# A change to a kernel

A Trainium2 kernel in Tile. Each change is traced through the code before it is run; then its result is given, and at the end why.

## The inputs

From the reference program:

~~~python
D_MODEL = 1024
BATCH = 1
SEQ = 2048
DEPTH = 1
HEAD_DIM = 64
SSM_WIDTH = 3 * D_MODEL // 8
FFT_WIDTH = D_MODEL // 4
ATT_WIDTH = D_MODEL - SSM_WIDTH - FFT_WIDTH
SSM_GROUP = 16
SSM_GROUPS = SSM_WIDTH // SSM_GROUP
SSM_STATE = 64
FFT_HEADS = FFT_WIDTH // HEAD_DIM
N_Q_HEADS = ATT_WIDTH // HEAD_DIM
N_KV_HEADS = 2
GQA_GROUP = N_Q_HEADS // N_KV_HEADS
KV_WIDTH = N_KV_HEADS * HEAD_DIM
IN_WIDTH = SSM_WIDTH + FFT_WIDTH + ATT_WIDTH + 2 * KV_WIDTH
WINDOW = 128
BLOCK = 128
KV_SPAN = 3 * BLOCK
D_FF = ((8 * D_MODEL // 3 + 255) // 256) * 256
DT_MIN = 1e-3
DT_MAX = 1e-1
RMS_EPS = 1e-6
NEG_INF = -1e30
kernel_name = 'hybrid_s5_fnet_swa_convffn_encoder'
_drawn_inputs = setup_inputs
def setup_inputs(seed: int = 0) -> dict:
    key = jax.random.key(seed)
    ks = iter(jax.random.split(key, 32))
    nrm = lambda shape, scale: scale * jax.random.normal(next(ks), shape, jnp.float32)
    L, D, G, P = DEPTH, D_MODEL, SSM_GROUPS, SSM_STATE
    lam_im_base = jnp.pi * jnp.arange(P, dtype=jnp.float32)
    return {
        'x': nrm((BATCH, SEQ, D), 1.0),
        'c': nrm((BATCH, D), 1.0),
        'w_ada': nrm((L, D, 6 * D), 0.5 * D ** -0.5),
        'b_ada': nrm((L, 6 * D), 0.01),
        'g_pre_mix': 1.0 + nrm((L, D), 0.05),
        'g_post_mix': 1.0 + nrm((L, D), 0.05),
        'g_pre_ffn': 1.0 + nrm((L, D), 0.05),
        'g_post_ffn': 1.0 + nrm((L, D), 0.05),
        'w_in': nrm((L, D, IN_WIDTH), D ** -0.5),
        'lam_re': -0.5 + nrm((L, 2, G, P), 0.01),
        'lam_im': lam_im_base + nrm((L, 2, G, P), 0.01),
        'log_dt': jax.random.uniform(next(ks), (L, 2, G), jnp.float32,
                                     minval=math.log(DT_MIN), maxval=math.log(DT_MAX)),
        'b_re': nrm((L, 2, G, P, SSM_GROUP), (2 * SSM_GROUP) ** -0.5),
        'b_im': nrm((L, 2, G, P, SSM_GROUP), (2 * SSM_GROUP) ** -0.5),
        'c_re': nrm((L, G, SSM_GROUP, P), (2 * P) ** -0.5),
        'c_im': nrm((L, G, SSM_GROUP, P), (2 * P) ** -0.5),
        'd_skip': nrm((L, SSM_WIDTH), 1.0),
        'w_glu': nrm((L, SSM_WIDTH, SSM_WIDTH), SSM_WIDTH ** -0.5),
        'w_fft': nrm((L, FFT_HEADS, HEAD_DIM, HEAD_DIM), HEAD_DIM ** -0.5),
        'sink': nrm((L, N_Q_HEADS), 1.0),
        'w_out': nrm((L, D, D), D ** -0.5),
        'w_up': nrm((L, D, 2 * D_FF), D ** -0.5),
        'conv_w': nrm((L, 3, 2 * D_FF), 3 ** -0.5),
        'conv_b': nrm((L, 2 * D_FF), 0.01),
        'w_down': nrm((L, D_FF, D), D_FF ** -0.5),
    }
def setup_inputs(seed=0):
    import zlib
    import numpy as np
    out = dict(_drawn_inputs(seed))
    spreads = {}
    factors = {'b_ada': 3.643,
     'g_post_ffn': 2.819,
     'lam_re': 64.0,
     'log_dt': 24.76,
     'b_re': 22.984,
     'b_im': 23.968,
     'conv_b': 8.0,
     'lam_im': 8.0,
     'c_re': 8.0,
     'c_im': 8.0}
    for name, (base, spread) in spreads.items():
        noise = np.random.default_rng([zlib.crc32(name.encode()), seed]).standard_normal(out[name].shape)
        drawn = base * np.exp(spread * noise) if base else spread * noise
        out[name] = __import__('jax').numpy.asarray(drawn.astype(out[name].dtype))
    for name, factor in factors.items():
        out[name] = (out[name] * factor).astype(out[name].dtype)
    return out
~~~

## The kernel

This version passes the check below. Parts that the changes do not touch are left out, as marked.

~~~python
import math
from contextlib import ExitStack
import numpy as np
import concourse.bass as bass
import concourse.tile as tile
from concourse import mybir
F32 = mybir.dt.float32
F16 = mybir.dt.float16
I32 = mybir.dt.int32
AF = mybir.ActivationFunctionType
ALU = mybir.AluOpType
X = mybir.AxisListType.X
P = 128
T = 2048
KD = 8
NFF = 22
UB = 1028
SW = 256.0
SA = 16.0
ISC = 1.0 / (SW * SA)
DELTA = 8e-6
# ... lines 22 to 25 left out
TP1 = 6.28125
TP2 = 1.9340515136718750e-3
TP3 = float(2 * math.pi - 6.28125 - 1.9340515136718750e-3)
PI_SAFE = 3.1415925
SIN_C = [(-1.0) ** k / math.factorial(2 * k + 1) for k in range(6, 0, -1)]
# ... lines 31 to 39 stand in the diff
    def set(self, t, val=None):
        self.t, self.val, self.done = t, val, True
class Sem:
    def __init__(self, n):
        self.free = [0.0] * n
    def give(self, t, n=1):
        self.free += [t] * n
        self.free.sort()
class Sched:
    def __init__(self):
        self.clk = {}
        self.procs = []
        self.fresh = []
# ... lines 53 to 59 stand in the diff
            try:
                r = p[2].send(val)
            except StopIteration:
                return False
            p[3] = r
            if r[0] == "w":
                if r[1].done:
                    val = r[1].t
                    continue
            elif r[0] == "acq":
                sem, n = r[1], r[2]
                if len(sem.free) >= n + (r[3] if len(r) > 3 else 0):
                    got, sem.free = sem.free[:n], sem.free[n:]
                    val = got[-1]
                    continue
            return True
    def run(self):
        while True:
            moved = True
            while moved:
# ... lines 80 to 86 left out
                for p in list(self.procs):
                    r = p[3]
                    if r[0] == "w" and r[1].done:
                        val = r[1].t
                    elif r[0] == "acq" and len(r[1].free) >= r[2] + (r[3] if len(r) > 3 else 0):
                        n = r[2]
                        val = r[1].free[n - 1]
# ... lines 94 to 102 left out
            for p in self.procs:
                r = p[3]
                if r[0] in ("w", "acq"):
                    continue
                st = max(self.clk.get(r[0], 0.0), r[2])
                if best is None or st < best[0] - 1e-9:
                    best = (st, p)
            assert best is not None, ("emission is stuck", [(p[1], p[2].__qualname__, p[3]) for p in self.procs])
# ... lines 111 to 116 stand in the diff
    n = 1
    for d in ap.shape[1:]:
        n *= d
    return n
class Builder:
# ... lines 122 to 125 left out
    NORM_SLACK = 2.0
# ... lines 127 to 130 left out
    def __init__(self, tc, ctx, A, O):
        self.tc, self.nc, self.A, self.O = tc, tc.nc, A, O
        nc = self.nc
        self.V, self.S, self.G, self.PE, self.SP = nc.vector, nc.scalar, nc.gpsimd, nc.tensor, nc.sync
        self.n = 0
        self.cpool = ctx.enter_context(tc.tile_pool(name="cst", bufs=1))
        self.pool = ctx.enter_context(tc.tile_pool(name="main", bufs=1))
# ... lines 138 to 143 stand in the diff
        return f"{s}_{self.n}"
    def u(self, shape, dt=F32):
        full = UB * 4 // (2 if dt == F16 else 4)
        cnt = int(np.prod(shape))
        assert cnt <= full, (shape, dt)
        t = self.pool.tile([P, full], dt, tag="u", name=self.nm("u"), bufs=self.UNITS)
        return self.shape(t[:, :cnt], shape)
# ... lines 151 to 158 left out
    def const(self, shape, dt=F32, name="c"):
        return self.cpool.tile(list(shape), dt, name=self.nm(name))
    def dt(self, shape, dt):
        return self.dram.tile(list(shape), dt, name=self.nm("d"))
    def dma(self, t, out, in_, rows=None):
        nbytes = out.shape[0] * cols(out) * (2 if out.dtype == F16 else 4)
        t = yield ("Q", max(0.5, nbytes / 340e3), t)
        self.SP.dma_start(out, in_)
        return t + 2.0
    def act(self, t, out, in_, func, **kw):
        t = yield ("A", 0.2 + 0.00084 * cols(out), t)
        self.S.activation(out, in_, func, **kw)
        return t + self.LAT
    def tt(self, t, out, a, b, op, eng="V"):
        t = yield (eng, 0.07 + (0.00105 if eng == "V" else 0.0022) * cols(out), t)
        (self.V if eng == "V" else self.G).tensor_tensor(out, a, b, op)
        return t + self.LAT
    def ts(self, t, out, a, s1, s2, op0, op1=None, eng="V"):
        t = yield (eng, 0.12 + (0.0008 if eng == "V" else 0.001) * cols(out), t)
        e = self.V if eng == "V" else self.G
        if op1 is None:
            e.tensor_scalar(out, a, s1, s2, op0)
        else:
            e.tensor_scalar(out, a, s1, s2, op0, op1)
        return t + self.LAT
    def stt(self, t, out, a, s, b, op0, op1):
        t = yield ("V", 0.13 + 0.00105 * cols(out), t)
        self.V.scalar_tensor_tensor(out, a, s, b, op0, op1)
        return t + self.LAT
# ... lines 188 to 199 left out
    def mm(self, t, ops):
        c = 0.0
        for o, a, b, _, _ in ops:
            n = cols(o)
            c += max(0.426, 0.001676 * n) if a.dtype == F32 else max(0.056, 0.000422 * n)
        t = yield ("PE", c, t)
        for o, a, b, st, sp in ops:
            self.PE.matmul(o, a, b, start=st, stop=sp)
        return t + self.LAT if sp else t
    def mm3(self, t, out, w, rhs, first=True, last=True):
        (wh, wl), (rh, rl) = w, rhs
        return self.mm(t, [(out, wh, rh, first, False), (out, wl, rh, False, False), (out, wh, rl, False, last)])
    def wstream(self, items, q, lead, raw):
        for (src, n), f in zip(items, q):
            t = yield ("acq", lead, 1)
            tr = yield ("acq", raw, 1)
            wf = self.u([n, P])
            w = self.u([2, n, P], F16)
            t = yield from self.dma(max(t, tr), wf, src.rearrange("p (k m) -> p k m", k=n))
            t = yield from self.act(t, w[:, HI], wf, AF.Copy, scale=SW)
            t = yield from self.stt(t, w[:, LO], wf, SW, w[:, HI], ALU.mult, ALU.subtract)
            raw.give(t)
            f.set(t, w)
    def weights(self, items, lead, raw=2, prio=0):
        q = [Fut() for _ in items]
# ... lines 225 to 234 stand in the diff
        self.bank["m"].give(t)
        t = yield from self.stt(t, r, s, 1.5, r, ALU.add, ALU.mult)
        return t
    def mod_scale(self, slots):
        A = self.A
        self.a1 = self.const([P, 8])
        g16, b1 = self.const([P, 8]), self.const([P, 8])
        one, row = self.const([1, 1]), self.const([1, 512])
# ... lines 243 to 245 left out
        t0 = yield from self.ts(t, b1, self.bada[:, 8:16], 1.0, None, ALU.add)
        for h in range(2):
            o = slice(4 * h, 4 * h + 4)
            ws = []
            for q in range(4):
                ta = yield ("acq", slots, 1)
                w = self.u([2, 512])
                ta = yield from self.dma(ta, w, A["w_ada0"][h, q].rearrange("p (a b) -> p a b", a=2))
# ... lines 254 to 269 left out
    def mod_shift(self, slots):
        A = self.A
        self.s1, mod = self.const([P, 8]), self.const([P, 8])
# ... lines 273 to 275 left out
        for k in range(8):
# ... lines 277 to 287 left out
            ta = yield ("w", self.f_a1[k // 4])
            self.f_as[k].set(max(t, ta))
    def setup(self):
        A = self.A
        self.ones, self.ccol = self.const([P, P]), self.const([P, 8])
        self.bada, self.gains = self.const([P, 48]), self.const([P, 4, 8])
        yield from self.mset(0, self.ones, 1.0 / 1024)
        t = yield from self.dma(0, self.ccol, A["c_col"])
        t = yield from self.dma(0, self.bada, A["b_ada"])
        t = yield from self.dma(0, self.gains, A["gains"])
        self.f_cst.set(t)
        self.par, self.sgn = self.const([P, 3, 48]), self.const([P, 1])
        t = yield from self.dma(0, self.par, A["s5par"])
        t = yield from self.dma(0, self.sgn, A["sgn"])
        self.f_par.set(t)
# ... lines 303 to 309 stand in the diff
            t = yield ("V", 1.2, t)
            V.tensor_tensor_reduce(out=w, in0=w, in1=self.crep, op0=ALU.mult, op1=ALU.add, scale=1.0, scalar=0.0,
# ... lines 312 to 318 stand in the diff
        t = yield from self.tt(t1, self.a2, self.a2, self.gains[:, 2], ALU.mult)
        self.f_modr.set(t)
    def affine_split(self, t, x, r, a, b, hi, lo):
        t = yield from self.stt(t, x, x, a, r, ALU.mult, ALU.mult)
        t = yield from self.act(t, hi, x, AF.Identity, bias=b)
        t = yield from self.stt(t, lo, x, b, hi, ALU.add, ALU.subtract)
        return t
    def affine_split2(self, t, x, r, a, b, hi, lo):
        t = yield from self.tt(t, x, x, r, ALU.mult, eng="G")
        t = yield from self.act(t, hi, x, AF.Identity, scale=a, bias=b)
# ... lines 329 to 331 left out
    def norm_x(self, c, slots):
        t0 = yield ("acq", slots, 1)
# ... lines 334 to 336 left out
        for q in range(4):
            x = self.u([2, 512])
            tx.append((yield from self.dma(t0, x, self.A["x"][:, 2 * q:2 * q + 2, c * 512:(c + 1) * 512])))
            xs.append(x)
        sq, ts_ = [], []
        for q in range(4):
            sq.append(self.u([2, 512]))
            t = yield from self.act(tx[q], sq[q], xs[q], AF.Square)
            if q % 2:
                ts_.append((yield from self.tt(t, sq[q - 1], sq[q - 1], sq[q], ALU.add, eng="G" if c and q == 1 else "V")))
        acc = sq[0]
# ... lines 348 to 354 stand in the diff
                ta = yield ("w", self.f_as[k])
                ta = yield from (self.affine_split2 if k % 2 else self.affine_split)(
                    max(tr, ta), xs[q][:, k % 2], rt[:, 0], self.a1[:, k:k + 1], self.s1[:, k:k + 1],
# ... lines 358 to 372 stand in the diff
                                AF.Copy, scale=ISC)
        self.bank["s"].give(t)
        if c % 2 == 1:
            k0 = (c // 2) * 128
            for g in range(8):
                t1 = yield from self.dma(t, self.ud[:, m * 8 + g, k0:k0 + 128].rearrange("(t c) k -> c t k", c=16),
                                         us[16 * g:16 * g + 16])
            if c == 3:
                done.set(t1)
    def ustream(self):
        wq, lead = self.weights([(self.A["w_in"][m], 8) for m in range(3)], 3, 1)
        self.ud = self.dt([P, 24, 256], F32)
        self.f_ud = [Fut() for _ in range(3)]
# ... lines 386 to 389 left out
        for c in range(4):
            if c % 2 == 0:
                us = [self.u([8, P]) for _ in range(3)]
            if c == 0:
                tb = yield ("acq", self.bank["s"], 3)
                pss = [self.ps("s") for _ in range(3)]
                for k in range(8):
                    th = yield ("w", self.f_h[k][0])
# ... lines 398 to 406 left out
    def zstream(self):
        A = self.A
# ... lines 409 to 411 left out
        wq = dict(zip(order[:7], wall))
# ... lines 413 to 416 left out
        for i in range(0, 16, 4):
# ... lines 418 to 420 left out
            for j in range(4):
                o = ps[:, j * P:(j + 1) * P]
                tk = slice(j * P, (j + 1) * P)
                for k in range(8):
                    th = yield ("w", self.f_h[k][i // 4])
# ... lines 426 to 432 left out
        st, fs = [self.u([T], F16) for _ in range(2)], [Fut() for _ in range(4)]
        for c in range(4):
            ps, t = yield from self.ztile(wq[5].val, wq[5].t, c)
            sl = slice(c * 512, (c + 1) * 512)
# ... lines 437 to 439 left out
        for m in range(3):
            t = yield from self.q_tile(m, wq[6 + m], 0)
            lead.give(t)
        for m in (3, 4):
            yield ("w", wq[m])
            w = wq[m].val
            st = [self.u([1024]) for _ in range(2)]
            fs = [Fut() for _ in range(4)]
            for c in range(4):
                ps, t = yield from self.ztile(w, wq[m].t, c)
                self.sc.spawn(self.f_evac(t, ps, st[c // 2][:, (c % 2) * 512:(c % 2) * 512 + 512], fs[c]))
            lead.give(t)
# ... lines 452 to 467 stand in the diff
    def hl_evac(self, t, ps, hi, lo, sc, done, tag="z"):
        t = yield from self.act(t, hi, ps, AF.Copy, scale=sc)
        t = yield from self.stt(t, lo, ps, sc, hi, ALU.mult, ALU.subtract)
        self.bank[tag].give(t)
        done.set(t)
    def store2(self, fs, src, dst, done):
        for f in fs:
            yield ("w", f)
        t = max(f.t for f in fs)
        for s, d in zip(src, dst):
            t1 = yield from self.dma(t, d, s)
# ... lines 479 to 512 left out
    def s5_consts(self):
        A = self.A
        M, ADD, SUB = ALU.mult, ALU.add, ALU.subtract
# ... lines 516 to 525 left out
        par = self.par
        are, aim, ldt = (par[:, i] for i in range(3))
        rr, mag, rs, rc, x0, x1, x2 = (sm[:, i] for i in range(7))
        dt, nr, qr, qi, inv, t0, t1 = (sn[:, i] for i in range(7))
        tw = sn[:, 7:11]
        PR, PI = self.pw[:, 0], self.pw[:, 1]
# ... lines 532 to 558 left out
        for i, tc_, ts_, eng in ((1, t1c, t1s, "V"), (2, t2c, t2s, "G")):
# ... lines 560 to 586 left out
        for dst, src in ((braw, A["b"][0]), (bswp, A["b"][1]), (cc[:, 0], A["cc"][0]), (cc[:, 1], A["cc"][1]),
                         (self.ident, A["ident"]), (self.perm, A["perm"]), (self.id16, A["ident"][0:16, 0:16]),
                         (self.dsk, A["d_skip"])):
# ... lines 590 to 607 left out
        for ts_ in (t1s, t2s):
# ... lines 609 to 612 left out
        self.yd = self.dt([P, 24, 256], F32)
        self.f_s5c.set(t)
    def phasors(self, t, tc_, ts_, i, rc, rs, mag, tw8, eng, done):
        M = ALU.mult
# ... lines 617 to 627 left out
    def s5_prep(self, slots):
        V, S, PE = self.V, self.S, self.PE
        t0 = yield ("w", self.f_s5c)
        for b in range(12):
# ... lines 632 to 634 left out
            PR, PI = self.pw[:, 0], self.pw[:, 1]
# ... lines 636 to 705 left out
    def s5_chain(self):
# ... lines 707 to 711 left out
        M, ADD, SUB = ALU.mult, ALU.add, ALU.subtract
        while True:
# ... lines 714 to 721 left out
            XA, XB = self.ps("s"), self.ps("s")
# ... lines 723 to 783 left out
        fe, fo, d = self.u([2, 1028], F16), self.u([2, 1028], F16), self.u([1025])
        t1 = yield from self.tt(t, d[:, 1:1024], lo_[:, 1:1024], rev, ALU.subtract)
        yield from self.mset(t, d[:, 0:1], 0.0)
        t = yield from self.tt(t1, lo_[:, 1:1024], lo_[:, 1:1024], rev, ALU.add)
        for src, dst, tt_ in ((d[:, :1024], fo, t1), (lo_, fe, t)):
# ... lines 789 to 793 left out
    def fft_w(self):
        A = self.A
        wf = self.const([P, 2, 64])
# ... lines 797 to 825 left out
    def fft_chan(self, m, ab, fab, done):
# ... lines 827 to 829 left out
        t0 = max(self.f_cw.t, self.f_fold[m].t)
        fe, fo = self.f_fold[m].val
        for i, f in ((0, fe), (1, fo)):
            dst = self.u([2, 8, P], F16)
            ab.append(dst)
            w = self.cw[i]
            for par in range(2):
# ... lines 837 to 839 left out
                for j in range(4):
                    tk = slice(par + 256 * j, par + 256 * j + 255, 2)
                    t = yield from self.mm3(t, ps[:, j * P:(j + 1) * P], (f[:, HI, tk], f[:, LO, tk]),
                                            (w[:, HI, m], w[:, LO, m]))
                sl = slice(4 * par, 4 * par + 4)
                self.sc.spawn(self.hl_evac(t, ps.rearrange("p (a b) -> p a b", a=4), dst[:, HI, sl],
                                           dst[:, LO, sl], 1.0 / SW, fab[2 * i + par]), 2)
        tb = yield ("acq", self.bank["z"], 1)
# ... lines 848 to 854 left out
        done.set(t, a10)
    def fft(self):
        NS = 16.0 / (SW * SA * 8.0 * math.sqrt(2048.0))
        q, lead = [Fut() for _ in range(4)], Sem(2)
        self.sc.spawn(self.dft_stream(q, lead), 3)
        ab = [[] for _ in range(2)]
        fab = [[Fut() for _ in range(4)] for _ in range(2)]
        fa = [Fut() for _ in range(2)]
        for m in range(2):
            self.sc.spawn(self.fft_chan(m, ab[m], fab[m], fa[m]), 2)
        t0 = 0.0
        for m in range(2):
            t0 = max(t0, (yield ("w", fa[m])))
        ev, te, sp = [[] for _ in range(2)], [0.0] * 2, self.const([P, 2, 2], name="spec")
        for i in range(2):
            for m in range(2):
                ev[m].append(self.u([2, 512]))
            for par in range(2):
                j = 2 * i + par
                td = yield ("w", q[j])
                tb = q[j].val
                for m in range(2):
                    yield ("w", fab[m][j])
                    tz = yield ("acq", self.bank["z"], 1)
                    ps = self.ps("z")
                    t = max(td, tz, fab[m][j].t, t0)
                    a10, a10x = fa[m].val, j == 0
                    for k in range(4):
                        s = 4 * par + k
                        t = yield from self.mm3(t, ps, (ab[m][i][:, HI, s], ab[m][i][:, LO, s]),
                                                (tb[HI][:, k], tb[LO][:, k]), k == 0, k == 3 and not a10x)
                    if a10x:
                        t = yield from self.mm(t, [(ps, a10[:, x], self.alt, False, x == 1) for x in range(2)])
                    self.sc.spawn(self.dft_evac(t, ps, ev[m][i], par, NS, te, m), 2)
                lead.give(t)
                if par == i:
                    tb = yield ("acq", self.bank["m"], 1)
                    ps = self.ps("m")
                    for m in range(2):
                        ops = [(ps[:, m:m + 1], ab[m][i][:, x, 4 * par + k], self.spc[:, k, i:i + 1], k == 0 and x == 0,
                                i == 1 and k == 3 and x == 1) for k in range(4) for x in range(2)]
                        if i == 0:
                            ops += [(ps[:, m:m + 1], fa[m].val[:, x], self.alt[:, 0:1], False, x == 1) for x in range(2)]
                        ts_ = yield from self.mm(max(t, tb), ops)
                    ts_ = yield from self.act(ts_, sp[:, i], ps[:, 0:2], AF.Copy, scale=NS)
                    self.bank["m"].give(ts_)
        for m in range(2):
            self.sc.spawn(self.fft_out(max(ts_, te[m]), m, ev[m], sp[:, :, m]), 2)
    def dft_evac(self, t, ps, e, par, NS, te, m):
        if par == 0:
            t = yield from self.act(t, e[:, 0], ps, AF.Copy, scale=NS)
        else:
            t = yield from self.stt(max(t, te[m]), e[:, 1], ps, -NS, e[:, 0], ALU.mult, ALU.add)
            t = yield from self.stt(t, e[:, 0], ps, NS, e[:, 0], ALU.mult, ALU.add)
        te[m] = t
        self.bank["z"].give(t)
    def fft_out(self, t, m, ev, sp):
        a, b = ev[0][:, 0], ev[0][:, 1]
        c, d = ev[1][:, 0], ev[1][:, 1]
        y = [self.u([1024]) for _ in range(2)]
        ADD, SUB = ALU.add, ALU.subtract
        for o, p, q, op in ((y[0][:, 0:512], a, c, SUB), (y[1][:, 1023:512:-1], a[:, 1:512], c[:, 1:512], ADD),
                            (y[0][:, 1023:512:-1], b[:, 1:512], d[:, 1:512], ADD), (y[1][:, 0:512], b, d, SUB),
                            (y[0][:, 512:513], sp[:, 0:1], sp[:, 1:2], SUB),
                            (y[1][:, 512:513], sp[:, 0:1], sp[:, 1:2], ADD)):
            t1 = yield from self.tt(t, o, p, q, op)
        yo = [self.u([T], F16) for _ in range(2)]
        for q in range(2):
            sl = slice(q * 1024, q * 1024 + 1024)
            t = yield from self.cast(t1, yo[HI][:, sl], y[q])
            t = yield from self.tt(t, yo[LO][:, sl], y[q], yo[HI][:, sl], SUB)
        for x in range(2):
            t1 = yield from self.dma(t, self.ycd[:, 3 + m, x], yo[x])
        self.f_yfft[m].set(t1)
    def glu(self):
# ... lines 930 to 972 stand in the diff
        self.bank["z"].give(t)
        src = ys[i // 2][:, 2 * (i % 2):2 * (i % 2) + 2].rearrange("p a b -> p (a b)")
        t = yield from self.stt(t, sg, src, SA, sg, ALU.mult, ALU.mult)
        v = sg.rearrange("p (t k) -> p k t", t=2)
        oh, ol = (yo[x].rearrange("p (k t) -> p k t", t=8)[:, :, 2 * i:2 * i + 2] for x in range(2))
        t = yield from self.cast(t, oh, v)
        t = yield from self.tt(t, ol, v, oh, ALU.subtract)
        done.set(t)
    def att_setup(self):
        deps = self.f_qc[0] + [self.f_k, self.f_vd]
        for f in deps + [self.f_yd[G_ATT]]:
            yield ("w", f)
        A = self.A
# ... lines 986 to 994 left out
    def att(self, worker):
        V, PE, SP = self.V, self.PE, self.SP
        for hb in range(8):
# ... lines 998 to 1007 left out
            if worker == 0:
                ta = yield ("w", self.f_att)
                if hb >= 2:
                    ta = yield ("w", self.f_ya[2 * hb - 4])
# ... lines 1012 to 1113 left out
            t = yield from self.stt(t, ya[LO][:, :, ql:ql + 128], pv, 1.0 / SW, ya[HI][:, :, ql:ql + 128],
                                    ALU.mult, ALU.subtract)
            self.bank[bt].give(t)
            self.f_ya[n].set(t)
    def presplit(self):
        self.wod = self.dt([8, P, 2048], F16)
        wq, lead = self.weights([(self.A["w_out"][m], 8) for m in range(8)], 1, 1)
        for m in range(8):
            t = yield ("w", wq[m])
            t = yield from self.dma(t, self.wod[m], wq[m].val.rearrange("p a b c -> p (a b c)"))
            lead.give(t)
# ... lines 1125 to 1131 stand in the diff
            t = yield from self.dma(max(t, self.f_wod.t), w.rearrange("p a b c -> p (a b c)"), self.wod[q.index(f) % 8])
            f.set(t, w)
    def proj(self):
        self.x1d = self.dt([P, 8, T], F32)
        self.h2d = self.dt([2, P, 8, 1536], F16)
        q = [Fut() for _ in range(32)]
        lead = Sem(3)
        self.sc.spawn(self.wo_stream(q, lead))
# ... lines 1140 to 1161 stand in the diff
            for m in range(8):
                tw = yield ("w", q[8 * c + m])
# ... lines 1164 to 1179 stand in the diff
        t = yield from self.act(max(t, tp), acc[:, min(m, 1)], ps, AF.Square, scale=ISC)
        self.bank["z"].give(t)
        if m == 0:
            t = yield from self.ts(t, acc[:, 0], acc[:, 0], DELTA, None, ALU.add)
        else:
            t = yield from self.tt(t, acc[:, 0], acc[:, 0], acc[:, 1], ALU.add)
        fs[m].set(max(t, t1))
    def post(self, c, fs, ys, acc, tail):
        A = self.A
        sl = slice(c * 512, (c + 1) * 512)
        yield ("w", self.f_modr)
        xs, tx = [], []
        def load(q):
            x = self.u([2, 512])
            tx.append((yield from self.dma(0, x, A["x"][:, 2 * q:2 * q + 2, sl])))
            xs.append(x)
        for q in range(2):
# ... lines 1197 to 1227 stand in the diff
                for j in range(2):
                    t1 = yield from self.dma(t1, self.h2d[x][:, 4 * j:4 * j + 4, (c - 1) * 512:c * 512], h2[x][j])
        self.f_h2[c].set(t1, h2)
    PIECES = ((0, 1), (1, 1), (2, 2))
    def ffn(self):
        A = self.A
        self.cwt, self.carry = self.const([P, 44, 4]), self.const([P, 44, 2])
        yield from self.dma(0, self.cwt, A["cw"])
        yield ("w", self.f_z)
        items = []
        for _ in self.PIECES:
            items += [(A["w_up"][i, s], 8) for i in range(NFF) for s in range(2)]
            items += [(A["w_down"][m][:, 1024 * j:1024 * j + n * P], n) for m in range(8) for j, n in ((0, 8), (1, 8), (2, 6))]
        wq, lead = self.weights(items, 6, 2)
# ... lines 1242 to 1253 stand in the diff
                    self.sc.spawn(self.h2_load(self.PIECES[p + 1][0] + j, go, f), 0)
            gs = [Fut() for _ in range(NFF)]
            pairs = Sem(4 - nc_)
            for i in range(NFF):
                yield ("acq", pairs, 1)
                if nc_ == 2:
                    g = self.u([2, UB], F16)
                else:
                    if i % 2 == 0:
                        g2 = self.u([2, 2, 512], F16)
                    g = g2[:, i % 2]
                bk = []
                for s in range(2):
                    f = next(wq)
                    tw = yield ("w", f)
                    w = f.val
                    for q in range(nc_):
# ... lines 1271 to 1280 stand in the diff
                self.sc.spawn(self.ffn_act(c0, nc_, i, bk, g, gs[i], pairs))
            yield from self.ffn_down(c0, nc_, gs, wq, lead, go)
    def h2_load(self, c, go, f):
        t0 = yield ("w", go)
        tw = yield ("w", self.f_h2[c])
        h2 = [[self.u([4, 512], F16) for _ in range(2)] for _ in range(2)]
        for x in range(2):
            for j in range(2):
                t = yield from self.dma(max(t0, tw), h2[x][j], self.h2d[x][:, 4 * j:4 * j + 4, (c - 1) * 512:c * 512])
# ... lines 1290 to 1294 left out
    def piece(c0, nc_):
        t0 = max(512 * c0 - 1, 0)
        t1 = 512 * (c0 + nc_) - 1
        return t0, (T if t1 == T - 1 else t1) - t0
    def ffn_act(self, c0, nc_, i, bk, g, done, pairs):
# ... lines 1300 to 1303 left out
        for s in range(2):
            ch = 2 * i + s
# ... lines 1306 to 1338 left out
    def ffn_down(self, c0, nc_, gs, wq, lead, go):
        NT = self.piece(c0, nc_)[1]
        chunks = [(0, NT)] if nc_ == 1 else self.LAST
        ssq = self.u([UB])
        ys, fs, fx = [], [[Fut() for _ in chunks] for _ in range(8)], [Fut() for _ in range(8)]
        for m in range(8):
# ... lines 1345 to 1373 left out
            if m == 6:
                self.sc.spawn(self.x1_load(c0, nc_, t, fx), 3)
                rr = self.u([UB])
# ... lines 1377 to 1379 left out
        ps = ps[:, :cols(y[:, o])]
# ... lines 1381 to 1389 left out
    def x1_load(self, c0, nc_, t0, fx):
        p0, NT = self.piece(c0, nc_)
        for m in range(8):
# ... lines 1393 to 1397 left out
                x1 = x2[:, m % 2]
            t = yield from self.dma(t0, x1[:, :NT], self.x1d[:, m, p0:p0 + NT])
            fx[m].set(t, x1)
    def ffn_out(self, c0, nc_, ch, f, fx, ys, ssq, rr):
# ... lines 1402 to 1408 stand in the diff
            t = yield from self.stt(tr, y, y, self.gf[:, m:m + 1], rr[:, o], ALU.mult, ALU.mult)
            t = yield from self.tt(max(t, tx), y, y, x1, ALU.add, eng="VG"[m % 2])
            yield from self.dma(t, self.O["out"][m * P:(m + 1) * P, p0 + ch[0]:p0 + ch[0] + ch[1]], y)
    def build(self):
# ... lines 1413 to 1419 stand in the diff
        self.f_k = Fut()
        self.f_vd, self.f_z, self.f_s5c, self.f_s5q, self.f_cw, self.f_att, self.f_modr, self.f_wod, self.f_pj = F(9)
        self.f_yd, self.f_q, self.f_ya, self.f_h2 = F(12), F(8), F(16), F(4)
        self.s5q, self.s5end, self.yatt = [], False, {}
        sp = self.sc.spawn
        sp(self.setup())
        xslots = Sem(3)
        sp(self.norm_x(0, xslots))
        adas = Sem(12)
        sp(self.mod_scale(adas))
        sp(self.mod_shift(adas))
# ... lines 1431 to 1437 stand in the diff
        sp(self.zstream(), 2)
        sp(self.mod_rest(), 4)
        sp(self.late(), 3)
        self.sc.run()
    def late(self):
        sp = self.sc.spawn
        yield ("w", self.f_ud[2])
        sp(self.presplit(), 4)
        sp(self.fft_w(), 4)
# ... lines 1447 to 1449 left out
        self.ycd = self.dt([P, 5, 2, T], F16)
# ... lines 1451 to 1471 left out
    for par in range(2):
        tt = 2 * (128 * np.arange(4)[None, :] + t[:, None]) + par
# ... lines 1474 to 1523 left out
def _program(arrs):
    import concourse.bacc as bacc
    nc = bacc.Bacc("TRN2", target_bir_lowering=False, num_devices=1)
    A = {k: nc.dram_tensor(k, v.shape, mybir.dt.from_np(v.dtype), kind="ExternalInput").ap() for k, v in arrs.items()}
# ... lines 1528 to 1541 left out
~~~

## The check

Each version is built for the chip and then run in the instruction-level simulator with its race detector on. The run must end, and the outputs must be finite and agree with the reference within bounds. A version can fail by a data race, a semaphore race, a deadlock, NaN or inf, wrong values, a read of memory that it has not written, or a refusal by the build. The simulator fills memory that was never written with NaN and refuses most reads of bytes that still belong to an earlier tile. Tile gives a tile its slot at its first write; tiles of one tag take their slots in the order in which the code first writes them, while other ready work may be reordered; a deadlock over slots is found when the kernel is built. The race detector takes semaphore waits and drains, with what follows from them, as order. Queue order serves between TensorE's matmuls and transposes, except in the row-tile case below; on another engine it does not order a compute instruction's write after an earlier compute instruction's read, whatever the distance. It also counts as data races, when nothing orders them, two engines on one PSUM bank and 32-partition quadrant, reads included; two matmuls from different row tiles of one tiling mode into one bank and quadrant; and two Pool instructions in which different Q7 cores both read or both write the same 16 partitions, the cores being counted from each operand's start partition. A wait on an engine's compute instruction covers its earlier compute instructions. Most reads of SBUF or PSUM bytes last written under another tensor's name are refused, padding included.

## Change 1, to the kernel above

~~~diff
--- before.py
+++ after.py
@@ -31,9 +31,13 @@
 COS_C = [(-1.0) ** k / math.factorial(2 * k) for k in range(7, 0, -1)]
 EXP_C = [1.0 / 5040, 1.0 / 720, 1.0 / 120, 1.0 / 24, 1.0 / 6, 0.5, 1.0]
 HI, LO = 0, 1
-G_CHAN = 4
-G_ATT = 10
-G_GLU = 8
+G_CHAN = 3
+G_ATT = 7
+G_GLU = 10
+G_MOD = 12
+G_ZR = 8
+PK = 100
+BIAS = {}
 class Fut:
     def __init__(self):
         self.t, self.val, self.done = 0.0, None, False
@@ -53,7 +57,7 @@
         self.seq = 0
     def spawn(self, gen, prio=0):
         self.seq += 1
-        p = [prio, self.seq, gen, None, True]
+        p = [prio, self.seq, gen, None, BIAS.get(gen.__name__, 0.0)]
         self.fresh.append(p)
     def _advance(self, p, val):
         while True:
@@ -111,6 +115,7 @@
             st, p = best
             r = p[3]
             self.clk[r[0]] = st + r[1]
+            self.tc.cur_priority = 1000000 + int(PK * (st - p[4]))
             if not self._advance(p, st + r[1]):
                 self.procs.remove(p)
 def cols(ap):
@@ -138,6 +143,7 @@
         self.psum = ctx.enter_context(tc.tile_pool(name="ps", bufs=1, space=bass.MemoryType.PSUM))
         self.dram = ctx.enter_context(tc.tile_pool(name="dr", bufs=1, space=bass.MemoryType.DRAM))
         self.sc = Sched()
+        self.sc.tc = tc
         self.bank = {k: Sem(n) for k, n in self.PTAGS.items()}
     def nm(self, s):
         self.n += 1
@@ -225,10 +231,12 @@
         ls = Sem(lead)
         self.sc.spawn(self.wstream(items, q, ls, Sem(raw)), prio)
         return q, ls
-    def rnorm(self, t, ssq, cn, r, s, slack=0.0):
+    def rnorm(self, ssqs, cn, r, s, slack=0.0):
         tb = yield ("acq", self.bank["m"], 1)
         p = self.ps("m")[:, :cn]
-        t = yield from self.mm(max(t + slack, tb), [(p, self.ones, ssq, True, True)])
+        for i, (t, a) in enumerate(ssqs):
+            tb = yield from self.mm(max(t + slack, tb), [(p, self.ones, a, i == 0, i == len(ssqs) - 1)])
+        t = tb
         t = yield from self.act(t, r, p, AF.Abs_reciprocal_sqrt)
         t = yield from self.act(t, s, r, AF.Square)
         t = yield from self.stt(t, s, p, -0.5, s, ALU.mult, ALU.mult)
@@ -303,7 +311,7 @@
     def mod_rest(self):
         A, V = self.A, self.V
         mod = self.const([P, 32])
-        yield ("w", self.f_as[7])
+        yield ("w", self.f_yd[G_MOD] if G_MOD < 12 else self.f_as[7])
         for j in range(32):
             w = self.u([1024])
             t = yield from self.dma(0, w, A["w_ada"][8 + j])
@@ -312,7 +320,8 @@
                                    accum_out=mod[:, j:j + 1])
         self.gm, self.a2, self.s2, self.gf = (self.const([P, 8]) for _ in range(4))
         t = yield from self.tt(t, mod, mod, self.bada[:, 16:48], ALU.add)
-        yield from self.tt(t, self.gm, mod[:, 0:8], self.gains[:, 1], ALU.mult)
+        t1 = yield from self.tt(t, self.gm, mod[:, 0:8], self.gains[:, 1], ALU.mult)
+        yield from self.ts(t1, self.gm, self.gm, ISC, None, ALU.mult)
         yield from self.tt(t, self.gf, mod[:, 24:32], self.gains[:, 3], ALU.mult)
         yield from self.ts(t, self.s2, mod[:, 8:16], SA, None, ALU.mult)
         t1 = yield from self.ts(t, self.a2, mod[:, 16:24], 1.0, SA, ALU.add, ALU.mult)
@@ -348,7 +357,7 @@
         t = yield from self.tt(max(ts_), acc, acc, sq[2], ALU.add)
         t = yield from self.stt(t, acc[:, 0], acc[:, 0], DELTA, acc[:, 1], ALU.add, ALU.add)
         rt = self.u([2, 512])
-        tr = yield from self.rnorm(t, acc[:, 0], 512, rt[:, 0], rt[:, 1])
+        tr = yield from self.rnorm([(t, acc[:, 0])], 512, rt[:, 0], rt[:, 1])
         h = self.h[c] = [[self.u([4, 512], F16) for _ in range(2)] for _ in range(2)]
         for q in range(4):
             for k in (2 * q, 2 * q + 1):
@@ -358,15 +367,22 @@
                     h[HI][k // 4][:, k % 4], h[LO][k // 4][:, k % 4])
                 self.f_h[k][c].set(ta)
         slots.give(ta)
+        if c:
+            yield ("w", self.f_ud[2])
+            for x in range(2):
+                for j in range(2):
+                    ta = yield from self.dma(ta, self.hd[x][:, 4 * j:4 * j + 4, (c - 1) * 512:c * 512], h[x][j])
+            self.f_hd[c].set(ta)
     def hk(self, k, c, sl=slice(None)):
         return tuple(self.h[c][x][k // 4][:, k % 4, sl] for x in range(2))
-    def ztile(self, w, tw, c, spare=0, tag="z"):
+    def ztile(self, w, tw, c, spare=0, tag="z", fh=None):
         t = yield ("acq", self.bank[tag], 1, spare)
         ps = self.ps(tag)
         t = max(t, tw)
         for k in range(8):
-            th = yield ("w", self.f_h[k][c])
-            t = yield from self.mm3(max(t, th), ps, (w[:, HI, k], w[:, LO, k]), self.hk(k, c), k == 0, k == 7)
+            th = fh.t if fh else (yield ("w", self.f_h[k][c]))
+            r = tuple(fh.val[x][k // 4][:, k % 4] for x in range(2)) if fh else self.hk(k, c)
+            t = yield from self.mm3(max(t, th), ps, (w[:, HI, k], w[:, LO, k]), r, k == 0, k == 7)
         return ps, t
     def u_evac(self, t, us, ps, m, c, done):
         t = yield from self.act(t, us[:, :, (c % 2) * 64:(c % 2) * 64 + 64], ps.rearrange("p (k t) -> p t k", t=8),
@@ -452,16 +468,31 @@
             self.sc.spawn(self.fold(fs, st, self.f_fold[m - 3]))
         self.sc.spawn(self.zrest(wall[7:], lead), 3)
     def zrest(self, wq, lead):
+        yield ("w", self.f_yd[G_ZR])
+        fs, room = [Fut() for _ in range(4)], Sem(1)
+        self.sc.spawn(self.h_load(fs, room), 3)
         for c in range(1, 4):
+            yield ("w", fs[c])
             for m in range(3):
-                t = yield from self.q_tile(m, wq[m], c)
+                t = yield from self.q_tile(m, wq[m], c, fs[c])
+                if m == 1:
+                    room.give(t)
                 if c == 3:
                     lead.give(t)
         self.f_z.set(t)
-    def q_tile(self, m, wf, c):
+    def h_load(self, fs, room):
+        for c in range(1, 4):
+            t0 = yield ("acq", room, 1)
+            t1 = yield ("w", self.f_hd[c])
+            h = [[self.u([4, 512], F16) for _ in range(2)] for _ in range(2)]
+            for x in range(2):
+                for j in range(2):
+                    t = yield from self.dma(max(t0, t1), h[x][j], self.hd[x][:, 4 * j:4 * j + 4, (c - 1) * 512:c * 512])
+            fs[c].set(t, h)
+    def q_tile(self, m, wf, c, fh=None):
         yield ("w", wf)
         st, f = self.u([2, 512], F16), Fut()
-        ps, t = yield from self.ztile(wf.val, wf.t, c, 2 if c else 0)
+        ps, t = yield from self.ztile(wf.val, wf.t, c, 2 if c else 0, fh=fh)
         self.sc.spawn(self.hl_evac(t, ps, st[:, HI], st[:, LO], SA * ISC / 8, f), 2)
         self.sc.spawn(self.store2([f], [st], [self.qd[m, :, :, c * 512:(c + 1) * 512]], self.f_qc[c][m]), 2)
         return t
@@ -930,43 +961,43 @@
         A = self.A
         yield ("w", self.f_yd[G_GLU])
         wq, lead = self.weights([(A["w_glu"][m], 3) for m in range(3)], 2, 1)
-        ys, yh, ty = [], [], []
+        ys, yh, fy = [], [], []
         for m in range(3):
-            for f in self.f_yd[4 * m:4 * m + 4]:
-                yield ("w", f)
-            tf = max(f.t for f in self.f_yd[4 * m:4 * m + 4])
-            yy = [self.u([4, 256]) for _ in range(2)]
-            hl = [self.u([8, 256], F16) for _ in range(2)]
+            yield ("w", self.f_yd[4 * m + 1])
+            ys.append([self.u([4, 256]) for _ in range(2)])
+            yh.append([self.u([8, 256], F16) for _ in range(2)])
+            fy.append([Fut() for _ in range(2)])
             for q in range(2):
-                for g in range(8):
-                    t = yield from self.dma(tf, yy[q][16 * g:16 * g + 16],
-                                            self.yd[64 * q:64 * q + 64, m * 8 + g].rearrange("(t c) k -> c t k", c=16))
-                t = yield from self.act(t, yy[q], yy[q], AF.Gelu_apprx_tanh)
-                sl = slice(4 * q, 4 * q + 4)
-                t = yield from self.act(t, hl[HI][:, sl], yy[q], AF.Copy, scale=SA)
-                t = yield from self.stt(t, hl[LO][:, sl], yy[q], SA, hl[HI][:, sl], ALU.mult, ALU.subtract)
-            ys.append(yy)
-            yh.append(hl)
-            ty.append(t)
-        t0 = max(ty)
+                self.sc.spawn(self.glu_in(m, q, ys[m][q], yh[m], fy[m][q]), 1)
         for m in range(3):
-            t = yield ("w", wq[m])
+            tw = yield ("w", wq[m])
             w = wq[m].val
-            t0 = max(t, t0)
             yo = [self.u([T], F16) for _ in range(2)]
             fs = [Fut() for _ in range(4)]
             for i in range(4):
                 tb = yield ("acq", self.bank["z"], 1)
                 ps = self.ps("z")
                 sl = slice(2 * i, 2 * i + 2)
-                t = max(t0, tb)
+                t = max(tw, tb)
                 for k in range(3):
-                    t = yield from self.mm3(t, ps, (w[:, HI, k], w[:, LO, k]),
+                    ty = yield ("w", fy[k][i // 2])
+                    t = yield from self.mm3(max(t, ty), ps, (w[:, HI, k], w[:, LO, k]),
                                             tuple(yh[k][x][:, sl].rearrange("p a b -> p (a b)") for x in range(2)),
                                             k == 0, k == 2)
                 self.sc.spawn(self.glu_out(t, ps, i, ys[m], yo, fs[i]))
             lead.give(t)
             self.sc.spawn(self.store2(fs, yo, [self.ycd[:, m, x] for x in range(2)], self.f_yssm[m]))
+    def glu_in(self, m, q, y, hl, done):
+        for b in range(4):
+            tf = yield ("w", self.f_yd[4 * m + b])
+            for g in (2 * b, 2 * b + 1):
+                t = yield from self.dma(tf, y[16 * g:16 * g + 16],
+                                        self.yd[64 * q:64 * q + 64, m * 8 + g].rearrange("(t c) k -> c t k", c=16))
+        t = yield from self.act(t, y, y, AF.Gelu_apprx_tanh)
+        sl = slice(4 * q, 4 * q + 4)
+        t = yield from self.act(t, hl[HI][:, sl], y, AF.Copy, scale=SA)
+        t = yield from self.stt(t, hl[LO][:, sl], y, SA, hl[HI][:, sl], ALU.mult, ALU.subtract)
+        done.set(t)
     def glu_out(self, t, ps, i, ys, yo, done):
         sg = self.u([512])
         t = yield from self.act(t, sg, ps, AF.Sigmoid, scale=ISC)
@@ -1125,7 +1156,7 @@
         self.f_wod.set(t)
     def wo_stream(self, q, lead):
         yield ("w", self.f_wod)
-        yield ("w", self.f_yssm[2])
+        yield ("w", self.f_yd[11])
         for f in q:
             t = yield ("acq", lead, 1)
             w = self.u([2, 8, P], F16)
@@ -1140,22 +1171,14 @@
         tail = Sem(1)
         for c in range(4):
             sl = slice(c * 512, (c + 1) * 512)
-            deps = self.f_yssm + self.f_yfft + self.f_ya[4 * c:4 * c + 4]
-            for f in deps:
-                yield ("w", f)
-            t0 = max(f.t for f in deps)
             tl = yield ("acq", tail, 1)
-            t0 = max(t0, tl)
+            yield ("w", self.f_modr)
+            for f in self.f_ya[4 * c:4 * c + 4]:
+                ta = yield ("w", f)
             yc = [self.u([2, 2, 512], F16) for _ in range(3)]
-            for j in range(3):
-                n = min(2, 5 - 2 * j)
-                for i in range(n):
-                    t1 = yield from self.dma(t0, yc[j][:, i], self.ycd[:, 2 * j + i, :, sl])
-            t0 = t1
-            def rhs(k):
-                if k < 5:
-                    return yc[k // 2][:, k % 2, HI], yc[k // 2][:, k % 2, LO]
-                return self.yatt[c][HI][:, k - 5], self.yatt[c][LO][:, k - 5]
+            fk = [Fut() for _ in range(5)]
+            for k, f in enumerate(self.f_yssm + self.f_yfft):
+                self.sc.spawn(self.yc_load(k, tl, f, yc[k // 2][:, k % 2], sl, fk[k]), 1)
             ys = [self.u([2, 512]) for _ in range(4)]
             acc = self.u([2, 512])
             fs = [Fut() for _ in range(8)]
@@ -1164,16 +1187,26 @@
                 w = q[8 * c + m].val
                 tb = yield ("acq", self.bank["z"], 1)
                 ps = self.ps("z")
-                t = max(t0, tb, tw)
-                for k in range(8):
-                    t = yield from self.mm3(t, ps, (w[:, HI, k], w[:, LO, k]), rhs(k), k == 0, k == 7)
+                t = max(tb, tw, tl, self.f_modr.t)
+                for i, k in enumerate((5, 6, 7, 3, 4, 0, 1, 2)):
+                    if k < 5:
+                        tk = yield ("w", fk[k])
+                        r = yc[k // 2][:, k % 2, HI], yc[k // 2][:, k % 2, LO]
+                    else:
+                        tk = ta
+                        r = self.yatt[c][HI][:, k - 5], self.yatt[c][LO][:, k - 5]
+                    t = yield from self.mm3(max(t, tk), ps, (w[:, HI, k], w[:, LO, k]), r, i == 0, i == 7)
                 lead.give(t)
                 if 8 * c + m == self.ATT1:
                     self.f_pj.set(t)
                 self.sc.spawn(self.proj_evac(t, ps, ys[m // 2][:, m % 2], acc, m, fs))
             self.sc.spawn(self.post(c, fs, ys, acc, tail))
+    def yc_load(self, k, t, f, dst, sl, done):
+        t1 = yield ("w", f)
+        t = yield from self.dma(max(t, t1), dst, self.ycd[:, k, :, sl])
+        done.set(t)
     def proj_evac(self, t, ps, y, acc, m, fs):
-        t1 = yield from self.act(t, y, ps, AF.Copy, scale=ISC)
+        t1 = yield from self.act(t, y, ps, AF.Copy, scale=self.gm[:, m:m + 1])
         tp = 0.0
         if m:
             tp = yield ("w", fs[m - 1])
@@ -1197,31 +1230,37 @@
             yield from load(q)
         t = yield ("w", fs[7])
         t = max(f.t for f in fs)
+        slack = self.NORM_SLACK if c else 0.0
         rt = self.u([2, 512])
-        tr = yield from self.rnorm(max(t, self.f_modr.t), acc[:, 0], 512, rt[:, 0], rt[:, 1], self.NORM_SLACK if c else 0.0)
-        acc = self.u([2, 512])
+        tr = yield from self.rnorm([(max(t, self.f_modr.t), acc[:, 0])], 512, rt[:, 0], rt[:, 1], slack)
+        rb = rt[:, 0:1].to_broadcast([P, 2, 512])
+        sqs = []
         for q in range(4):
             y, x = ys[q], xs[q]
-            for i in range(2):
-                t = yield from self.stt(tr, y[:, i], y[:, i], self.gm[:, 2 * q + i:2 * q + i + 1], rt[:, 0],
-                                        ALU.mult, ALU.mult)
+            t = yield from self.tt(tr, y, y, rb, ALU.mult)
             t = yield from self.tt(max(t, tx[q]), y, y, x, ALU.add, eng="VGVG"[q])
             yield from self.dma(t, self.x1d[:, 2 * q:2 * q + 2, sl], y)
-            t = yield from self.act(t, acc if q == 0 else x, y, AF.Square)
-            if q:
+            t = yield from self.act(t, x, y, AF.Square)
+            if q == 0:
+                t = yield from self.ts(t, x[:, 0], x[:, 0], DELTA, None, ALU.add)
+                acc = x
+            elif c:
                 t = yield from self.tt(t, acc, acc, x, ALU.add)
+            sqs += [(t, x[:, 0]), (t, x[:, 1])]
             if q < 2:
                 yield from load(q + 2)
-        t = yield from self.stt(t, acc[:, 0], acc[:, 0], DELTA, acc[:, 1], ALU.add, ALU.add)
+        if c:
+            t = yield from self.tt(t, acc[:, 0], acc[:, 0], acc[:, 1], ALU.add)
+            sqs = [(t, acc[:, 0])]
         rt = self.u([2, 512])
-        tr = yield from self.rnorm(t, acc[:, 0], 512, rt[:, 0], rt[:, 1], self.NORM_SLACK if c else 0.0)
+        tr = yield from self.rnorm(sqs, 512, rt[:, 0], rt[:, 1], slack)
         h2 = [[self.u([4, 512], F16) for _ in range(2)] for _ in range(2)]
-        for q in range(4):
-            y = ys[q]
-            for i in range(2):
-                k = 2 * q + i
-                t1 = yield from self.affine_split(tr, y[:, i], rt[:, 0], self.a2[:, k:k + 1], self.s2[:, k:k + 1],
-                                                  h2[HI][k // 4][:, k % 4], h2[LO][k // 4][:, k % 4])
+        for k in range(8):
+            t1 = yield from (self.affine_split2 if k % 2 else self.affine_split)(
+                tr, ys[k // 2][:, k % 2], rt[:, 0], self.a2[:, k:k + 1], self.s2[:, k:k + 1],
+                h2[HI][k // 4][:, k % 4], h2[LO][k // 4][:, k % 4])
+            if c == 0:
+                self.f_h2k[k].set(t1, h2)
         tail.give(t1)
         if c:
             for x in range(2):
@@ -1242,12 +1281,8 @@
         wq = iter(wq)
         self.bi = 0
         f_in = [[Fut() for _ in range(nc_)] for _, nc_ in self.PIECES]
-        f_in[0] = [self.f_h2[0]]
         for p, (c0, nc_) in enumerate(self.PIECES):
-            h2 = []
-            for f in f_in[p]:
-                th = yield ("w", f)
-                h2.append(f.val)
+            fk = [[f] * 8 for f in f_in[p]] if p else [self.f_h2k]
             go = Fut()
             if p + 1 < len(self.PIECES):
                 for j, f in enumerate(f_in[p + 1]):
@@ -1271,10 +1306,12 @@
                         tag = self.next_bank(nc_)
                         tb = yield ("acq", self.bank[tag], 1)
                         ps = self.ps(tag)
-                        t = max(tb, tw, th)
+                        t = max(tb, tw)
                         for k in range(8):
-                            t = yield from self.mm3(t, ps, (w[:, HI, k], w[:, LO, k]),
-                                                    (h2[q][HI][k // 4][:, k % 4], h2[q][LO][k // 4][:, k % 4]),
+                            th = yield ("w", fk[q][k])
+                            h2 = fk[q][k].val
+                            t = yield from self.mm3(max(t, th), ps, (w[:, HI, k], w[:, LO, k]),
+                                                    (h2[HI][k // 4][:, k % 4], h2[LO][k // 4][:, k % 4]),
                                                     k == 0, k == 7)
                         bk.append((t, tag, ps))
                     lead.give(t)
@@ -1402,7 +1439,7 @@
         p0, NT = self.piece(c0, nc_)
         t = yield ("w", f)
         o = slice(ch[0], ch[0] + ch[1])
-        tr = yield from self.rnorm(t, ssq[:, o], ch[1], rr[:, o], ssq[:, o], self.NORM_SLACK)
+        tr = yield from self.rnorm([(t, ssq[:, o])], ch[1], rr[:, o], ssq[:, o], self.NORM_SLACK)
         for m in range(8):
             tx = yield ("w", fx[m])
             y, x1 = ys[m][:, o], fx[m].val[:, o]
@@ -1413,7 +1450,8 @@
         F = lambda n: [Fut() for _ in range(n)]
         self.f_par = Fut()
         self.f_cst, self.f_as, self.f_ml, self.f_a1 = Fut(), F(8), F(2), F(2)
-        self.h = {}
+        self.h, self.hd = {}, self.dt([2, P, 8, 1536], F16)
+        self.f_hd, self.f_h2k = F(4), F(8)
         self.f_h = [F(4) for _ in range(8)]
         self.f_v, self.f_fold, self.f_yfft, self.f_yssm = F(4), F(2), F(2), F(3)
         self.f_qc = [F(3) for _ in range(4)]
@@ -1431,7 +1469,7 @@
         for c in range(1, 4):
             sp(self.norm_x(c, xslots))
         sp(self.s5_consts(), 1)
-        sp(self.s5_prep(Sem(3)), 1)
+        sp(self.s5_prep(Sem(4)), 1)
         for _ in range(3):
             sp(self.s5_chain(), 1)
         sp(self.ustream(), 1)
~~~

### Trace

**1. Hunks in order.**
- Constants: `G_CHAN`, `G_ATT` and `G_GLU` move; `G_MOD`, `G_ZR`, `PK` and `BIAS` are new.
- `spawn`: `p[4]` becomes a float. `run` writes `tc.cur_priority`.
- `rnorm`: takes a list and makes one accumulation group in an "m" bank.
- `mod_rest`: `gm` is multiplied by `ISC`.
- `norm_x`: stores `h` for c=1..3 to DRAM `hd`. `ztile`, `zrest`, `h_load` and `q_tile` read it back into new "u" tiles.
- `glu`: loading is split into `glu_in`, six processes.
- `wo_stream` gates on `f_yd[11]`. `proj` loads per k, and sums in order 5,6,7,3,4,0,1,2. `proj_evac` scales by `gm`.
- `post`: broadcast multiply, squares into `x`, alternating split, `f_h2k`.
- `ffn`: waits per k. `ffn_out` uses the new `rnorm` form. `build` adds `hd` and futures. `s5_prep` gets `Sem(4)`.

**2. Priority.** `int(PK * (st - p[4]))` needs a number. `BIAS.get(gen.__name__, 0.0)` gives 0.0, and `self.sc.tc = tc` precedes any `run`. Priorities change which ready instruction goes first; dependencies and the first-write order of a tag stay. Whether lines 80 to 86 read `p[4]` is not printed.

**3. `rnorm` accumulation.** With one entry: i=0, start True, stop True, as before. With eight (c=0): i=0 starts, i=1..6 are (False, False), i=7 stops. All write the same `p`, 512 fp32 columns, one bank, 128 partitions. The Trainium skill's PSUM page says a `first_mm` clears the whole bank's bits in the written quadrants; only i=0 does that, and the bank is held from `acq` until `self.bank["m"].give(t)`. No second group can open there. Matmuls of other processes between them go to other banks. The ACT read follows i=7.

**4. `gm` scaling.** Before: y = ps·ISC, then y·gm·r. Now y = ps·(gm·ISC), then y·r. The statistic still comes from `ps` with `Square, scale=ISC`, so it excludes `gm`, as the norm requires. Is `gm` written before `proj_evac` reads it? `proj` does `yield ("w", self.f_modr)` for every c before spawning, and `f_modr.set` comes after both `gm` instructions in `mod_rest`. The scale operand is `[P,1]` fp32, which the ScalarE page allows as a pointer operand. `post` no longer reads `gm`, so `ISC` enters once.

Could the wait on `f_modr` stall? `mod_rest` waits `f_as[7]` because `G_MOD` is 12, and needs nothing of `proj`.

**5. `post` arithmetic.** `rt[:, 0:1]` is [P,1,512], broadcast to [P,2,512], matching `y`. Both SBUF inputs start at partition 0, so no quadrant hazard. q=0: y·r, plus x, store, then `Square` into `x`, whose last reader was the add; Tile tracks that reuse. DELTA goes to `x[:,0]` once.

- c=0: x0 to x3 stay separate, giving eight entries; the sum is all eight squares plus DELTA.
- c=2: `acc` is x0, to which x1, x2, x3 are added; then the halves are added, one entry. Same sum.

128·8e-6/1024 gives 1e-6 either way.

In c=0, `load(2)` and `load(3)` take slots while x0 and x1 live until the matmuls. Four x tiles are held, where before there were `acc` and the loaded x tiles. The growth is small, and the old `acc` pair no longer needs an extra unit. `UNITS` is left out.

**6. Alternating split.** Odd k takes `affine_split2` with `a2`, `s2`: x·r on Pool, then Identity with scale a and bias b, mathematically the same hi as the other branch. `norm_x` makes the same use of its four arguments with `a1`, `s1`. The Pool operands are both SBUF, all 128 partitions, each core on its own 16. `y` is destroyed, and its `x1d` store was emitted earlier, so the overwrite waits. The low part's lines 329 to 331 are not printed.

**7. `hd` round trip.** Write c=1: `hd[x][:, 4j:4j+4, 0:512]` from `h[x][j]` of [4,512]. Read c=1: the same slice. c=3: columns 1024:1536, within 1536. Emission order: `h_load` waits `f_hd[c]`, set after four stores, so the read depends on a recorded write. Every byte read has been written. `ztile` with `fh` takes `fh.val[x][k // 4][:, k % 4]`, the same layout as `hk`. c=0 still uses `self.h[0]`.

Room: `Sem(1)` lets c=1 load; after m=1 of c=1 it lets c=2 load; likewise c=3. `zrest` waits `fs[c]` only after the give, so the emission proceeds. Eight h units overlap briefly; the m=2 matmuls that free the old four need a PSUM bank and their weight, not a later h tile.

**8. Gate cycles.** `norm_x` tail waits `f_ud[2]` after `slots.give(ta)`, and of `norm_x` the u stream needs only `f_h`, set before. `zrest` waits `f_yd[8]`; attention later waits `f_qc`; the S5 chain shows no dependence on either. No cycle is visible.

**9. `glu_in`.** b=0: groups 0,1; b=3: groups 6,7; together 8 groups × 16 = 128 partitions, all written before Gelu. 24 groups over 12 blocks is two each, so `f_yd[4m+b]` matches groups 8m+2b and 8m+2b+1. `fy[k][i // 2]` picks half 0 for i=0,1 (`hl` rows 0..3) and half 1 for i=2,3 (rows 4..7). `glu_out` reads `ys[m][i // 2]`, whose future was waited at k=m.

Slot question: ten `ys` and `yh` units may be held while block 11 still needs chain tiles. Gate 10 instead of 8 lets fewer blocks remain, but m=2's `ys` tiles can now be written before block 11 ends. The total rests on `UNITS` and unseen chain lines. `s5_prep(Sem(4))` adds one more prepared block. This is the largest open risk.

**10. Bank holding.** `proj` takes one z bank, writes k=5,6,7, then waits for fft and glu. `glu` takes one z bank and may wait for `f_yd[11]`. The call with spare 2 needs three free, so z has at least 3 banks; two holders leave one for fft. `glu`'s wait needs the chain, which prints "s" banks. `proj`'s wait needs `glu`, already holding its bank. `zrest` may be delayed while fewer than three are free, but neither holder waits for it beyond attention tiles already awaited.

`wo_stream` gates on `f_yd[11]`, and `glu` does not need its tiles. Its weights take three lead slots before glu ends, released only through `proj`; another small slot addition.

**11. `proj` sums.** i=0 is k=5 with start, i=7 is k=2 with stop; the eight k's appear once each. `yc_load` k=4 writes `yc[2][:, 0]`, read as `yc[4//2][:, 0]`. `yc[2][:, 1]` is never written nor read.

**12. `ffn`.** p=0: `fk = [self.f_h2k]`, nc_=1, q=0; k=0 and k=7 both set in `post(0)` with `h2`. p=2: two lists of eight equal futures. The bank is now acquired before the wait. If it were the last "m" bank, `post(0)`'s `rnorm` would be stuck; `next_bank` is left out, and only one bank is ever held at that point.

**13. Weighing.** Arithmetic, indices and data order close. What remains is slot or bank exhaustion in unseen totals: D is the main alternative, with H for an operand form behind it. The riskiest new access is the reload of `hd`, closed by `t1 = yield ("w", self.f_hd[c])` after the four stores. The forecast is a pass.

Verdict before the run: it passes the check (chance of passing: 73 in 100).

### Result

The version read memory that it had not written, or went out of bounds.

~~~text
RuntimeError: Attempt to read data for sbuf tensor u_597_4106 (id: 389) accessed memory that's potentially conflicting with
  - u_636_4345 (line 155, 
~~~

## Trying a fix

The simulator refused a read of `u_597_4106`: its bytes conflict with `u_636_4345`, a tile from the `u` allocator at line 155. The message is cut there, so the reader is inferred. A likely one is `dft_evac`. Its `par == 1` process reads `e[:, 0]`, which the `par == 0` process writes on "A". Only the number `te[m]` links them; no future is waited. `run` emits the smallest start time, so with the "A" clock ahead, the first "V" `stt` precedes that `act` and reads an unwritten half of a reused slot. `fft_out` has the same slip with `te[m]`. The moved `G_CHAN`, `G_ATT` and `G_GLU` likely set it off. The repair must order emission; futures at the handover do so whatever the gates.

~~~diff
--- before.py
+++ after.py
@@ -897,5 +897,6 @@
         for m in range(2):
             t0 = max(t0, (yield ("w", fa[m])))
-        ev, te, sp = [[] for _ in range(2)], [0.0] * 2, self.const([P, 2, 2], name="spec")
+        ev, sp = [[] for _ in range(2)], self.const([P, 2, 2], name="spec")
+        fev = [[Fut() for _ in range(4)] for _ in range(2)]
         for i in range(2):
             for m in range(2):
@@ -917,5 +918,5 @@
                     if a10x:
                         t = yield from self.mm(t, [(ps, a10[:, x], self.alt, False, x == 1) for x in range(2)])
-                    self.sc.spawn(self.dft_evac(t, ps, ev[m][i], par, NS, te, m), 2)
+                    self.sc.spawn(self.dft_evac(t, ps, ev[m][i], par, NS, fev[m], j), 2)
                 lead.give(t)
                 if par == i:
@@ -931,14 +932,18 @@
                     self.bank["m"].give(ts_)
         for m in range(2):
-            self.sc.spawn(self.fft_out(max(ts_, te[m]), m, ev[m], sp[:, :, m]), 2)
-    def dft_evac(self, t, ps, e, par, NS, te, m):
+            self.sc.spawn(self.fft_out(ts_, m, ev[m], sp[:, :, m], fev[m]), 2)
+    def dft_evac(self, t, ps, e, par, NS, fs, j):
         if par == 0:
             t = yield from self.act(t, e[:, 0], ps, AF.Copy, scale=NS)
         else:
-            t = yield from self.stt(max(t, te[m]), e[:, 1], ps, -NS, e[:, 0], ALU.mult, ALU.add)
+            tp = yield ("w", fs[j - 1])
+            t = yield from self.stt(max(t, tp), e[:, 1], ps, -NS, e[:, 0], ALU.mult, ALU.add)
             t = yield from self.stt(t, e[:, 0], ps, NS, e[:, 0], ALU.mult, ALU.add)
-        te[m] = t
         self.bank["z"].give(t)
-    def fft_out(self, t, m, ev, sp):
+        fs[j].set(t)
+    def fft_out(self, t, m, ev, sp, fs):
+        for f in fs:
+            tf = yield ("w", f)
+            t = max(t, tf)
         a, b = ev[0][:, 0], ev[0][:, 1]
         c, d = ev[1][:, 0], ev[1][:, 1]
~~~

Each odd evacuation now follows the even one of the same tile in the code, and `fft_out` follows all four, so both halves of every `ev` tile are written before they are read. No tile or bank is added. A waiting odd evacuation keeps its "z" bank, but the even one already holds its own and ends without it. The main doubt is that the cut message may concern a left-out reader; changed emission order may also move slot pressure. Chance of passing: 64 in 100.

The patched version passed the check.

The run confirms that linking the FFT evacuations and `fft_out` by futures removes the refusal; the patched version was not run on a chip. It does not show which of the two reads was refused, nor that the moved gates set it off, and neither handover was tested alone. The patch cures the fault: `fft_out` reads both tiles of its `m`, so it must follow both odd evacuations; its waits on the two even ones add no order, since each odd one has already waited for its even one. The change stays whole; only emissions ahead of those writes are given up.

## Why change 1 failed

`Sched.run` emits the ready request with the earliest start, and Tile takes that emission as program order: a float passed between processes holds nothing back, while `yield ("w", ...)` does. The rule comes from the code, the refusal from the check. Before the change, only the clock values kept these lines in order. A chip would be harmed: Tile makes a write that is emitted late wait for the earlier read, never the read for the write, so the sums take old bytes.

The trace in hindsight. No step visited `dft_evac` or `fft_out`. Step 2 came nearest: "dependencies and the first-write order of a tag stay". That holds for Tile's priorities. But the gates, new costs and new processes also shift `self.clk`, and `st = max(self.clk.get(r[0], 0.0), r[2])` chooses emission order, from which Tile derives dependencies.

The printed code showed the gap: `te[m] = t` is a plain list entry, and `fft_out` was spawned with no wait on the evacuations, whereas most handovers in the changed lines use `("w", ...)` on a `Fut`. The patched version gives these two the same form.

Step 12's "only one bank is ever held at that point" was given without its reason, but it holds for `ffn` at p=0: there its loop waits for all eight `fk[q][k]` inside the first tile, before it can ask for a second bank. The broadcast, `hd`, `rnorm` and `glu_in` counts recheck correctly.

Step 13's "Arithmetic, indices and data order close" is false for data order, which had been followed only through the changed lines. It then named slot or bank exhaustion as what remained, which is not what the run reported.

To carry over. Where a kernel's emission order comes from modelled clocks, any change to gates, costs or processes calls for a check of how every producer and consumer in separate processes, even in unchanged code, is ordered in emission: a wait (direct or through other processes), a spawn that follows the write, or a list entry that follows the write and without which the consumer cannot go on, holds the order; a passed time alone need not.
